# A change to a kernel

A Trainium2 kernel in raw Bass. Each change is traced through the code before it is run; then its result is given, and at the end why.

## The inputs

From the reference program:

~~~python
D_MODEL = 1024
BATCH = 1
SEQ = 256
DEPTH = 2
GLA_HEADS = 4
GLA_DK = 128
GLA_DV = 256
GLA_RANK = 16
GLA_TAU = 16.0
GLA_CHUNK = 64
DIL_PATTERN = ((128, 1), (512, 4), (2048, 16))
DIL_HEADS = 8
DIL_HD = 64
ROPE_THETA = 10000.0
N_EXPERTS = 16
N_GROUPS = 4
EXPERTS_PER_GROUP = N_EXPERTS // N_GROUPS
TOP_K = 2
D_FF = 1024
LN_EPS = 1e-5
RMS_EPS = 1e-6
DN_ALPHA = (2 * DEPTH) ** 0.25
DN_BETA = (8 * DEPTH) ** -0.25
NEG_INF = -1e30
GLA_QK_W = GLA_HEADS * GLA_DK
GLA_V_W = GLA_HEADS * GLA_DV
N_DIL = len(DIL_PATTERN)
DIL_GROUP_W = DIL_HEADS * DIL_HD
N_BRANCH = 2
SPLITS = (GLA_QK_W, GLA_QK_W, GLA_V_W, GLA_V_W, GLA_RANK,
          N_DIL * DIL_GROUP_W, N_DIL * DIL_GROUP_W, N_DIL * DIL_GROUP_W, N_BRANCH * D_MODEL)
V_BLOCKS = (2, 7)
D_IN = sum(SPLITS)
SPLIT_POINTS = tuple(sum(SPLITS[:i + 1]) for i in range(len(SPLITS) - 1))
kernel_name = "hybrid_gla_dilated_gated_moe_deepnorm"
_drawn_inputs = setup_inputs
def setup_inputs(seed: int = 0) -> dict:
    key = jax.random.key(seed)
    ks = jax.random.split(key, 20)
    f32 = jnp.float32
    def nrm(k, shape, scale):
        return jax.random.normal(k, shape, f32) * scale
    x = nrm(ks[0], (BATCH, SEQ, D_MODEL), 1.0)
    offset = jax.random.randint(ks[1], (BATCH, 1), 0, SEQ)
    positions = (offset + jnp.arange(SEQ)[None, :]).astype(jnp.int32)
    col_scale = jnp.concatenate([jnp.full((n,), DN_BETA if i in V_BLOCKS else 1.0, f32)
                                 for i, n in enumerate(SPLITS)])
    w_in = nrm(ks[2], (DEPTH, D_MODEL, D_IN), D_MODEL ** -0.5) * col_scale
    w_alpha_up = nrm(ks[3], (DEPTH, GLA_RANK, GLA_QK_W), GLA_RANK ** -0.5)
    b_alpha = nrm(ks[4], (DEPTH, GLA_QK_W), 0.1)
    gla_norm = 1.0 + nrm(ks[5], (DEPTH, GLA_V_W), 0.02)
    w_gla_o = nrm(ks[6], (DEPTH, GLA_V_W, D_MODEL), GLA_V_W ** -0.5)
    w_att_o = nrm(ks[7], (DEPTH, DIL_GROUP_W, D_MODEL), DIL_GROUP_W ** -0.5)
    w_out = nrm(ks[8], (DEPTH, D_MODEL, D_MODEL), D_MODEL ** -0.5 * DN_BETA)
    ln1_g = 1.0 + nrm(ks[9], (DEPTH, D_MODEL), 0.02)
    ln1_b = nrm(ks[10], (DEPTH, D_MODEL), 0.02)
    w_router = nrm(ks[11], (D_MODEL, N_EXPERTS), D_MODEL ** -0.5)
    b_router = nrm(ks[12], (N_EXPERTS,), 0.01)
    w_e_gate = nrm(ks[13], (DEPTH, N_EXPERTS, D_MODEL, D_FF), D_MODEL ** -0.5)
    w_e_up = nrm(ks[14], (DEPTH, N_EXPERTS, D_MODEL, D_FF), D_MODEL ** -0.5)
    w_e_down = nrm(ks[15], (DEPTH, N_EXPERTS, D_FF, D_MODEL), D_FF ** -0.5 * DN_BETA)
    ln2_g = 1.0 + nrm(ks[16], (DEPTH, D_MODEL), 0.02)
    ln2_b = nrm(ks[17], (DEPTH, D_MODEL), 0.02)
    return {"x": x, "positions": positions, "w_in": w_in, "w_alpha_up": w_alpha_up,
            "b_alpha": b_alpha, "gla_norm": gla_norm, "w_gla_o": w_gla_o, "w_att_o": w_att_o,
            "w_out": w_out, "ln1_g": ln1_g, "ln1_b": ln1_b, "w_router": w_router,
            "b_router": b_router, "w_e_gate": w_e_gate, "w_e_up": w_e_up, "w_e_down": w_e_down,
            "ln2_g": ln2_g, "ln2_b": ln2_b}
def setup_inputs(seed=0):
    import zlib
    import numpy as np
    out = dict(_drawn_inputs(seed))
    spreads = {}
    factors = {}
    for name, (base, spread) in spreads.items():
        noise = np.random.default_rng([zlib.crc32(name.encode()), seed]).standard_normal(out[name].shape)
        drawn = base * np.exp(spread * noise) if base else spread * noise
        out[name] = __import__('jax').numpy.asarray(drawn.astype(out[name].dtype))
    for name, factor in factors.items():
        out[name] = (out[name] * factor).astype(out[name].dtype)
    return out
~~~

## The kernel

This version passes the check below. Parts that the changes do not touch are left out, as marked.

~~~python
from contextlib import ExitStack
import numpy as np
import concourse.bass as bass
from concourse import mybir
F32 = mybir.dt.float32
F16 = mybir.dt.float16
I32 = mybir.dt.int32
U32 = mybir.dt.uint32
ALU = mybir.AluOpType
ACT = mybir.ActivationFunctionType
AX = mybir.AxisListType
P = 128
TOK = 256
TT = TOK // P
DM = 1024
KT = DM // P
DEPTH = 2
HEADS, DK, DV, RANK, TAU = 4, 128, 256, 16, 16.0
CHUNK = 64
NCH = TOK // CHUNK
GROUPS, AH, HD = 3, 8, 64
E, EG, SLOTS = 16, 4, 64
PAIRS = E // 2
FF = 1024
LN_EPS, RMS_EPS = 1e-5, 1e-6
ALPHA = float((2 * DEPTH) ** 0.25)
NEG = -1e30
A_COL = 2 * HEADS * DK + 2 * HEADS * DV
D_COL = A_COL + RANK
RING = 6
CW = 4096
FRONT_CHUNKS = 24
PAIR_CHUNKS = 12
FRONT_ROUNDS = FRONT_CHUNKS // RING
STAGES = 3
PAIR_ROUNDS = PAIR_CHUNKS // STAGES
W_SCALE, X_SCALE = 64.0, 16.0
UNSCALE = 1.0 / (W_SCALE * X_SCALE)
TWO_PI_A = 6.28125
TWO_PI_B = 0.0019350051879882812
TWO_PI_C = float(2 * np.pi - TWO_PI_A - TWO_PI_B)
ROUND = 12582912.0
CONST = {}
# ... lines 44 to 49 left out
CONST_W = _at
# ... lines 51 to 53 left out
    def put(name, v):
        t[:, CONST[name][0]:CONST[name][1]] = v
# ... lines 56 to 77 left out
class Plan:
    def __init__(self, steps):
        self.start, self.size, n = {}, {}, 0
        for name, k in steps:
            assert name not in self.start, name
            self.start[name], self.size[name] = n, k
            n += k
        self.total = n
    def of(self, base):
        return lambda name, k=None: base * self.total + (self.start[name] + (self.size[name] if k is None else k))
UNITS = [(qt, h) for qt in range(TT) for h in range(AH)]
PE_PLAN = Plan(
# ... lines 90 to 104 left out
ACT_PLAN = Plan(
# ... lines 106 to 113 left out
DVE_PLAN = Plan(
# ... lines 115 to 119 left out
    + [(f"yg{j}", 1) for j in range(4)] + [(f"ya{j}", 2) for j in range(4)]
    + [(f"mo{c}{t}", 1) for c in range(2) for t in range(TT)]
    + [("ln1a", 7), ("ln1r", 1), ("ln1n0", 3), ("ln1n1", 3), ("x1T0", 1), ("x1T1", 1), ("xacc", 1)]
    + [("logits", 3), ("gate", 19), ("rank", 2), ("passes", 4), ("x_lo", 1), ("ln2a", 7), ("ln2r", 1), ("ln2n0", 3), ("ln2n1", 3)])
GATHER = [(h, k, part) for h in range(2) for k in range(KT) for part in range(2)]
PE_PASS = Plan([(f"xg{h}{k}{i}", 1) for h, k, i in GATHER] + [(f"g{t}{c}", 1) for t in range(TT) for c in range(2)])
ACT_PASS = Plan([(f"xg{h}{k}{i}", 1) for h, k, i in GATHER[0::2]]
                + [(f"g{t}{c}", 1) for t in range(TT) for c in range(2)])
DVE_PASS = Plan([("S0", 1), ("S1", 1), ("gated", 2)] + [(f"xg{h}{k}{i}", 1) for h, k, i in GATHER[1::2]] + [("next", 1)])
PE_PAIR = Plan([("yT0", 1), ("yT1", 1)] + [(f"y{t}{c}", 1) for t in range(TT) for c in range(2)])
ACT_PAIR = Plan([("silu0", 1), ("hh0", 1), ("silu1", 1), ("yT0", 1), ("hh1", 1), ("yT1", 1), ("yn0", 1), ("yn1", 1)])
DVE_PAIR = Plan([("x", 1), ("h0", 1), ("hl0", 1), ("h1", 1), ("hl1", 1), ("G", 1)]
                + [(f"y{t}{c}", 1) for t in range(TT) for c in range(2)])
PAIR_ORDER = [("gate", 0), ("up", 0), ("gate", 1), ("down", 0), ("up", 1), ("down", 1)]
def build(nc, x, positions, w_in, w_alpha_up, b_alpha, gla_norm, w_gla_o, w_att_o, w_out, ln1_g, ln1_b,
          w_router, b_router, w_e_gate, w_e_up, w_e_down, ln2_g, ln2_b, constants, out):
    with ExitStack() as ctx:
        def sb(name, shape, dt=F32):
            return ctx.enter_context(nc.sbuf_tensor(name, shape, dt))
        def sem(name):
            return ctx.enter_context(nc.semaphore(name))
        ctx.enter_context(nc.allow_non_contiguous_dma("small strided parameter loads"))
        ring = sb("ring", [P, RING, CW])
        x_nat = sb("x_nat", [P, TT, DM])
        xacc = sb("xacc", [P, TT, DM])
# ... lines 145 to 158 left out
        G_pair = sb("G_pair", [P, TOK])
# ... lines 160 to 176 left out
        bank = ctx.enter_context(nc.psum_tensor("bank", [P, 8, 512], F32))
        def part(a, width, pattern=None, **kw):
            v = area[:, a:a + width]
            return v.rearrange(pattern, **kw) if pattern else v
# ... lines 181 to 204 left out
        S = part(8192, 1024).bitcast(F16).rearrange("p (t e s) -> p t e s", t=TT, e=E)
        x_pair = part(9216, 1024).bitcast(F16).rearrange("p (k i s) -> p k i s", k=KT, i=2)
        G = part(10240, 2048, "p (r t) -> p r t", r=PAIRS)
# ... lines 208 to 210 left out
        yT = part(14336, 1024, "p (m j s) -> p m j s", m=8, j=2)
        yn = part(15360, 1024)
        def const(name, rows=P):
            a, b = CONST[name]
            return cst[0:rows, a:b]
# ... lines 216 to 219 left out
        def halves(b):
            return bank[:, b, :].rearrange("p (c t) -> p c t", c=2)
# ... lines 222 to 228 left out
        hi_done = sem("hi_done")
        split_done = sem("split_done")
        expert_done = sem("expert_done")
        x_ready = sem("x_ready")
        zeroed = sem("zeroed")
        rope_done = sem("rope_tables")
        rope_act = sem("rope_tables_act")
        pe_done, act_done, dve_done = sem("pe_done"), sem("act_done"), sem("dve_done")
        pe_pass, act_pass, dve_pass = sem("pe_pass"), sem("act_pass"), sem("dve_pass")
        pe_pair, act_pair, dve_pair = sem("pe_pair"), sem("act_pair"), sem("dve_pair")
        out_done = sem("out_done")
        apart_sem = sem("apart")
        block = ctx.enter_context(nc.Block())
        def apart(eng):
            eng.sem_inc(apart_sem, 1)
        def pass_loop(eng, layer, body, passes_reg):
            before = eng.snap(passes_reg)
            eng.wait_ge(dve_done, DVE_PLAN.of(layer)("passes"))
            apart(eng)
            n = eng.value_load(passes_sb[0:1, 0:1], min_val=1, max_val=TOK // SLOTS)
            with eng.Fori(0, n) as p:
                body(before + p)
            eng.reg_add(passes_reg, passes_reg, n)
# ... lines 252 to 263 left out
        def _(sp):
            passes_reg = sp.alloc_register("sp_passes")
            sp.reg_mov(passes_reg, 0)
            sp.dma_start(x_nat[:, :, :], x[0, :, :].rearrange("(t p) d -> p t d", p=P)).then_inc(setup_landed, 16)
            sp.dma_start(cst[:, :], constants).then_inc(setup_landed, 16)
            with sp.Fori(0, DEPTH) as layer:
                used = sp.snap(passes_reg) * (PAIRS * PAIR_CHUNKS)
                for c, (w, col, width) in enumerate(front):
                    if c < STAGES:
                        sp.wait_ge(split_done, used + (c + 1))
                    elif c < RING:
                        sp.wait_ge(expert_done, used + (c - STAGES + 1))
                    else:
                        sp.wait_ge(chunk_done, layer * FRONT_CHUNKS + (c - RING + 1))
                    src = w[:, bass.ds(layer, 1), :, col:col + width].rearrange("p o k c -> p (o k) c")
                    dst = ring[:, c % RING, :].rearrange("p (k c) -> p k c", c=width)
                    sp.dma_start(dst, src).then_inc(landed[c % RING], 16)
                sp.wait_ge(chunk_done, layer * FRONT_CHUNKS + (FRONT_CHUNKS - STAGES))
                def experts(q):
                    with sp.Fori(0, PAIRS) as pair:
                        n1 = (q * PAIRS + pair) * PAIR_CHUNKS
                        for c in range(PAIR_CHUNKS):
                            kind, j = PAIR_ORDER[c // 2]
                            sp.wait_ge(split_done, n1 + (c + 1))
                            src = expert_v[kind][:, bass.ds(layer * E + pair * 2 + j, 1), :,
                                                 (c % 2) * 512:(c % 2) * 512 + 512].rearrange("p o k c -> p (o k) c")
                            sp.dma_start(ring[:, c % STAGES, :].rearrange("p (k c) -> p k c", c=512), src)\
                              .then_inc(landed[c % STAGES], 16)
                pass_loop(sp, layer, experts, passes_reg)
            sp.wait_ge(x_ready, DEPTH + 1)
            sp.dma_start(out[0, :, :].rearrange("(t p) d -> p t d", p=P), x_nat[:, :, :]).then_inc(out_done, 16)
            sp.wait_ge(out_done, 16)
        @block.gpsimd
        def _(pool):
            pool.dma_start(w_r[:, :, :], w_router.rearrange("(k p) e -> p k e", p=P)).then_inc(router_landed, 16)
            pool.dma_start(b_r[:, :], b_router.rearrange("(o e) -> o e", o=1).partition_broadcast(P)
                           .rearrange("a o e -> a (o e)")).then_inc(router_landed, 16)
            pool.dma_start(cos[:, :].bitcast(I32), positions[0:1, :].partition_broadcast(P)
                           .rearrange("a o e -> a (o e)")).then_inc(router_landed, 16)
            with pool.Fori(0, DEPTH) as layer:
                pool.wait_ge(x_ready, layer + 1)
                apart(pool)
                pool.dma_start(w_a[:, :, :], w_in_v[:, bass.ds(layer, 1), :, A_COL:A_COL + RANK]
                               .rearrange("p o k c -> p (o k) c")).then_inc(small_landed, 16)
                pool.dma_start(w_au[:, :], w_alpha_up[bass.ds(layer, 1), :, :].rearrange("o r c -> (o r) c"))\
                    .then_inc(small_landed, 16)
                pool.dma_start(b_al[:, :], b_alpha[bass.ds(layer, 1), :].rearrange("o (h p) -> p (o h)", p=P))\
                    .then_inc(small_landed, 16)
                pool.dma_start(gnorm[:, :], gla_norm[bass.ds(layer, 1), :].rearrange("o (h p) -> p (o h)", p=P))\
                    .then_inc(small_landed, 16)
                nc.gpsimd.memset(attm, 0.0).then_inc(zeroed, 1)
                pool.dma_start(lnp[:, 0, :], ln1_g[bass.ds(layer, 1), :].partition_broadcast(P)
                               .rearrange("a o e -> a (o e)")).then_inc(ln1_landed, 16)
                pool.dma_start(lnp[:, 1, :], ln1_b[bass.ds(layer, 1), :].partition_broadcast(P)
                               .rearrange("a o e -> a (o e)")).then_inc(ln1_landed, 16)
                pool.wait_ge(dve_done, DVE_PLAN.of(layer)("ln1n1"))
                apart(pool)
                pool.dma_start(lnp[:, 0, :], ln2_g[bass.ds(layer, 1), :].partition_broadcast(P)
                               .rearrange("a o e -> a (o e)")).then_inc(ln2_landed, 16)
                pool.dma_start(lnp[:, 1, :], ln2_b[bass.ds(layer, 1), :].partition_broadcast(P)
                               .rearrange("a o e -> a (o e)")).then_inc(ln2_landed, 16)
        @block.tensor
        def _(pe):
# ... lines 327 to 332 left out
            def transposes(b, sources):
                for i, s in enumerate(sources):
                    mm = pe.transpose(bank[:, b, i * P:(i + 1) * P], s, ident)
                return mm
            with pe.Fori(0, DEPTH) as layer:
                Pn, A, D = PE_PLAN.of(layer), ACT_PLAN.of(layer), DVE_PLAN.of(layer)
                expert_rounds = pe.snap(passes_reg) * (PAIRS * PAIR_ROUNDS)
                def arrived(c):
                    n = layer * FRONT_ROUNDS + (c // RING + 1)
                    if c % RING < STAGES:
                        n = n + expert_rounds
                    pe.wait_ge(landed[c % RING], n * 16)
                def wide(c, width=512):
                    return ring[:, c % RING, :].rearrange("p (k c) -> p k c", c=width)
                def features(b, half, w, col, rhs, kt=KT):
                    for k in range(kt):
                        mm = pe.matmul(bank[:, b, half * TOK:(half + 1) * TOK], w[:, k, col:col + P], rhs[:, k, :],
                                       start=(k == 0), stop=(k == kt - 1))
                    return mm
                def tokens(b, t, w, lhs):
                    for k in range(KT):
                        mm = pe.matmul(bank[:, b, :], lhs[:, k, t * P:(t + 1) * P], w[:, k, :],
                                       start=(k == 0), stop=(k == KT - 1))
                    return mm
# ... lines 357 to 565 left out
                pe.matmul(bank[:, 7, 2 * E:3 * E], ones, sel[:, 0, :], start=True, stop=False)
                pe.matmul(bank[:, 7, 2 * E:3 * E], ones, sel[:, 1, :], start=False, stop=True).then_inc(pe_done, 1)
                def experts(q):
                    AP_, DP = ACT_PASS.of(q), DVE_PASS.of(q)
                    pe.wait_ge(dve_done, D("x_lo"))
                    pe.wait_ge(dve_pass, DP("S1"))
                    last_a, last_d = [None] * 3, [None] * 4
                    na = nd = 0
                    for n, (hf, k, i) in enumerate(GATHER):
# ... lines 575 to 580 left out
                        else:
                            if last_d[nd % 4]:
                                pe.wait_ge(dve_pass, DP(last_d[nd % 4]))
                            b, last_d[nd % 4] = 4 + nd % 4, step
                            nd += 1
# ... lines 586 to 589 left out
                        mm.then_inc(pe_pass, 1)
                    pe.wait_ge(dve_pass, DP("gated"))
                    for t in range(TT):
                        for c in range(2):
                            pe.wait_ge(act_pass, AP_(last_a[na % 3]))
                            transposes(na % 3, [S_gated[:, t, 2 * r:2 * r + 2, :].rearrange("p e s -> p (e s)")
                                                for r in range(4 * c, 4 * c + 4)]).then_inc(pe_pass, 1)
                            last_a[na % 3] = f"g{t}{c}"
                            na += 1
                    pe.wait_ge(act_pass, AP_("g11"))
                    pe.wait_ge(dve_pass, DP("next"))
                    apart(pe)
                    with pe.Fori(0, PAIRS) as pair:
                        r = q * PAIRS + pair
                        AR, DR = ACT_PAIR.of(r), DVE_PAIR.of(r)
                        pe.wait_ge(dve_pair, DR("x"))
                        for c in range(PAIR_CHUNKS):
                            kind, j = PAIR_ORDER[c // 2]
                            b = {"gate": 4, "up": 5, "down": 6}[kind]
                            if c % 2 == 0:
                                if kind == "gate" and j == 1:
                                    pe.wait_ge(act_pair, AR("silu0"))
                                if kind == "down":
                                    pe.wait_ge(dve_pair, DR(f"hl{j}"))
                                    if j == 1:
                                        pe.wait_ge(act_pair, AR("yT0"))
                                if kind == "up" and j == 1:
                                    pe.wait_ge(dve_pair, DR("h0"))
                            pe.wait_ge(split_done, r * PAIR_CHUNKS + (c + 1 + STAGES))
                            w = parts16[c % STAGES]
                            for m in range(4):
                                mo = (c % 2) * 4 + m
                                for k in range(KT):
                                    for n, (wi, xi) in enumerate(((0, 0), (0, 1), (1, 0))):
                                        if kind == "down":
                                            rhs = h16[:, j, xi, k * SLOTS:(k + 1) * SLOTS]
                                        else:
                                            rhs = x_pair[:, k, xi, j * SLOTS:(j + 1) * SLOTS]
                                        mm = pe.matmul(bank[:, b, mo * SLOTS:(mo + 1) * SLOTS],
                                                       w[:, wi, k, m * P:(m + 1) * P], rhs,
                                                       start=(k == 0 and n == 0), stop=(k == KT - 1 and n == 2))
                            mm.then_inc(expert_done, 1)
                        pe.wait_ge(act_pair, AR("yT1"))
                        for c in range(2):
                            transposes([7, 0][c], [yT[:, m, :, :].rearrange("p j s -> p (j s)")
                                                   for m in range(4 * c, 4 * c + 4)]).then_inc(pe_pair, 1)
                        pe.wait_ge(act_pair, AR("yn1"))
                        pe.wait_ge(dve_pair, DR("G"))
                        for t in range(TT):
                            for c in range(2):
                                pe.matmul(bank[:, [1, 2, 3, 7][2 * t + c], :], G_pair[:, t * P:(t + 1) * P],
                                          yn[:, c * 512:(c + 1) * 512], start=True, stop=True).then_inc(pe_pair, 1)
                pass_loop(pe, layer, experts, passes_reg)
        @block.scalar
        def _(act):
            passes_reg = act.alloc_register("act_passes")
            act.reg_mov(passes_reg, 0)
            act.wait_ge(rope_done, 8)
            act.activation(sin[:, :], area[:, 0:TOK], ACT.Sin).then_inc(rope_act, 1)
            act.activation(area[:, 256:512], area[:, 0:TOK], ACT.Abs).then_inc(rope_act, 1)
            act.wait_ge(rope_act, 2)
            act.activation(cos[:, :], area[:, 256:512], ACT.Sin, bias=const("half_pi"), scale=-1.0).then_inc(rope_act, 1)
            with act.Fori(0, DEPTH) as layer:
                Pn, A, D = PE_PLAN.of(layer), ACT_PLAN.of(layer), DVE_PLAN.of(layer)
                def quads(b):
                    return bank[:, b, :].rearrange("p (k t) -> p k t", k=4)
                act.wait_ge(x_ready, layer + 1)
                for t in range(TT):
                    act.wait_ge(pe_done, Pn(f"xT{t}0"))
                    act.activation(xT[:, 0:4, t * P:(t + 1) * P], quads(t), ACT.Copy).then_inc(act_done, 1)
                act.wait_ge(pe_done, Pn("a"))
                act.activation(aT[:, :], bank[0:RANK, 2, 0:TOK], ACT.Copy).then_inc(act_done, 1)
                for h in range(HEADS):
                    act.wait_ge(pe_done, Pn(f"z{h // 2}"))
# ... lines 664 to 667 left out
                act.wait_ge(act_done, A("soft", 1))
                act.activation(lb, lb, ACT.Exp, scale=-1.0).then_inc(act_done, 1)
                act.wait_ge(act_done, A("soft", 2))
                act.activation(lb, lb, ACT.Ln, bias=ones[:, 0:1]).then_inc(act_done, 1)
                act.wait_ge(dve_done, D("scan"))
                act.activation(q_t, lb, ACT.Exp, scale=1.0 / TAU).then_inc(act_done, 1)
                act.activation(k_t, lb, ACT.Exp, scale=-1.0 / TAU).then_inc(act_done, 1)
                act.activation(zb, zb, ACT.Exp, scale=1.0 / TAU).then_inc(act_done, 1)
                n = 0
                for c in range(2):
                    for t in range(TT):
                        act.wait_ge(pe_done, Pn(f"v{c}{t}"))
                        act.activation(v_g[:, t, c * 512:(c + 1) * 512], bank[:, n % 3, :], ACT.Copy).then_inc(act_done, 1)
                        n += 1
                for j in range(4):
# ... lines 683 to 685 left out
                for t in range(TT):
                    act.wait_ge(pe_done, Pn(f"ks{t}"))
                    act.activation(ks_n[:, t, :, :], quads(n % 3), ACT.Copy).then_inc(act_done, 1)
                    n += 1
                for h in range(HEADS):
# ... lines 691 to 695 left out
                for i in range(12):
                    act.wait_ge(pe_done, Pn(f"raw{i}"))
                    if i >= 2:
                        act.wait_ge(dve_done, D(f"rope{i - 2}"))
                    act.activation(raw[:, i % 2, :, :], halves(i % 2), ACT.Copy).then_inc(act_done, 1)
                n = 0
                for g in range(GROUPS):
                    for t in range(TT):
                        act.wait_ge(pe_done, Pn(f"vd{g}{t}"))
                        act.activation(v_d[:, t, g * 512:(g + 1) * 512], bank[:, n % 3, :], ACT.Copy).then_inc(act_done, 1)
                        n += 1
                for i in range(17):
                    if i < 16:
                        w = 3 * (UNITS[i][0] + 1) * P
                        act.wait_ge(dve_done, D(f"sc{i}"))
                        act.activation(prob[:, i % 2, 0:w], prob[:, i % 2, 0:w], ACT.Exp, bias=ntop[:, i:i + 1],
                                       scale=HD ** -0.5, accum_out=psum_l[:, i:i + 1]).then_inc(act_done, 1)
                    if i >= 1:
                        u = i - 1
# ... lines 715 to 721 left out
                for qt in range(TT):
                    act.wait_ge(pe_done, Pn(f"at{qt}"))
                    act.activation(attT[:, :, qt * P:(qt + 1) * P], quads(n % 3), ACT.Copy).then_inc(act_done, 1)
                    n += 1
                for j in range(8):
# ... lines 727 to 731 left out
                for t in range(TT):
                    act.wait_ge(pe_done, Pn(f"x1T{t}0"))
                    act.activation(xT[:, 0:4, t * P:(t + 1) * P], quads(t), ACT.Copy).then_inc(act_done, 1)
                act.wait_ge(dve_done, D("logits"))
                act.activation(e_t[:, :, :], e_t[:, :, :], ACT.Exp).then_inc(act_done, 1)
                act.activation(x16[:, 0, :, :], x_nat[:, :, :], ACT.Copy, scale=X_SCALE).then_inc(act_done, 1)
                def experts(q):
                    PP = PE_PASS.of(q)
                    for n, (hf, k, i) in enumerate(GATHER[0::2]):
                        act.wait_ge(pe_pass, PP(f"xg{hf}{k}{i}"))
                        act.activation(xg[:, k, i, hf * 512:(hf + 1) * 512], bank[:, n % 3, :], ACT.Copy)\
                            .then_inc(act_pass, 1)
                    n = len(GATHER) // 2
                    for t in range(TT):
                        for c in range(2):
                            act.wait_ge(pe_pass, PP(f"g{t}{c}"))
                            act.activation(G[:, 4 * c:4 * c + 4, t * P:(t + 1) * P], quads(n % 3), ACT.Copy)\
                                .then_inc(act_pass, 1)
                            n += 1
                    with act.Fori(0, PAIRS) as pair:
                        r = q * PAIRS + pair
                        n0 = r * PAIR_CHUNKS
                        PR, DR = PE_PAIR.of(r), DVE_PAIR.of(r)
                        def high(c):
                            act.wait_ge(landed[c % STAGES],
                                        ((layer + 1) * FRONT_ROUNDS + r * PAIR_ROUNDS + (c // STAGES + 1)) * 16)
                            act.wait_ge(expert_done, n0 + (c + 1))
                            act.activation(parts16[c % STAGES][:, 0, :, :],
                                           ring[:, c % STAGES, :].rearrange("p (k c) -> p k c", c=512), ACT.Copy,
                                           scale=W_SCALE).then_inc(hi_done, 1)
                        def used(kind, j):
                            act.wait_ge(expert_done, n0 + (2 * PAIR_ORDER.index((kind, j)) + 2 + STAGES))
                        def silu(j):
                            used("gate", j)
                            act.activation(hid[:, j, :], bank[:, 4, :], ACT.Silu, scale=UNSCALE).then_inc(act_pair, 1)
                        def high_h(j):
                            act.wait_ge(dve_pair, DR(f"h{j}"))
                            act.activation(h16[:, j, 0, :], hid[:, j, :], ACT.Copy).then_inc(act_pair, 1)
                        def y_out(j):
                            used("down", j)
                            act.activation(yT[:, :, j, :], bank[:, 6, :].rearrange("p (m s) -> p m s", m=8), ACT.Copy,
                                           scale=UNSCALE).then_inc(act_pair, 1)
                        for c in range(4):
                            high(c)
                        silu(0)
                        high(4)
                        high(5)
                        high_h(0)
                        high(6)
                        high(7)
                        silu(1)
                        high(8)
                        high(9)
                        y_out(0)
                        high(10)
                        high(11)
                        high_h(1)
                        y_out(1)
                        for c in range(2):
                            act.wait_ge(pe_pair, PR(f"yT{c}"))
                            act.activation(yn[:, c * 512:(c + 1) * 512], bank[:, [7, 0][c], :], ACT.Copy)\
                                .then_inc(act_pair, 1)
                pass_loop(act, layer, experts, passes_reg)
                act.wait_ge(dve_done, D("ln2a"))
                act.activation(rstd[:, :], rstd[:, :], ACT.Sqrt).then_inc(act_done, 1)
        @block.vector
        def _(dve):
            V = nc.vector
            passes_reg = dve.alloc_register("dve_passes")
            dve.reg_mov(passes_reg, 0)
            dve.wait_ge(setup_landed, 32)
# ... lines 803 to 807 left out
            dve.wait_ge(rope_done, 2)
            V.tensor_scalar(turns, ang, float(1 / (2 * np.pi)), ROUND, ALU.mult, ALU.add).then_inc(rope_done, 1)
            dve.wait_ge(rope_done, 3)
            V.tensor_scalar(turns, turns, -ROUND, None, ALU.add).then_inc(rope_done, 1)
            for i, c in enumerate((TWO_PI_A, TWO_PI_B, TWO_PI_C)):
                dve.wait_ge(rope_done, 4 + i)
# ... lines 814 to 819 left out
            with dve.Fori(0, DEPTH) as layer:
                Pn, A, D = PE_PLAN.of(layer), ACT_PLAN.of(layer), DVE_PLAN.of(layer)
                def quads(b):
                    return bank[:, b, :].rearrange("p (k t) -> p k t", k=4)
                def own(step, n=None):
                    dve.wait_ge(dve_done, D(step, n))
# ... lines 826 to 861 left out
                for c in range(NCH - 1):
                    for j in range(2):
# ... lines 864 to 866 left out
                        else:
                            own(f"upd{c - 1}{j}")
                            for i in range(2):
                                h = 2 * j + i
                                V.scalar_tensor_tensor(out=state[:, c, h, :], in0=state[:, c - 1, h, :],
                                                       scalar=dec[:, h, c:c + 1], in1=bank[:, 6 + j, i * DV:(i + 1) * DV],
                                                       op0=ALU.mult, op1=ALU.add).then_inc(dve_done, 1)
                dve.wait_ge(act_done, A("r3"))
                dve.wait_ge(small_landed, (layer + 1) * 64)
# ... lines 876 to 881 left out
                for j in range(2):
                    dve.wait_ge(pe_done, Pn(f"ss{j}"))
                    V.tensor_scalar(rms[:, 2 * j:2 * j + 2, :], halves(3 if j == 0 else 2), 1.0 / DV, RMS_EPS,
                                    ALU.mult, ALU.add).then_inc(dve_done, 1)
                for j in range(2):
                    dve.wait_ge(act_done, A(f"rms{j}"))
# ... lines 888 to 904 left out
                def attention_out(qt):
                    dve.wait_ge(act_done, A(f"ex{8 * qt + 7}"))
                    V.reciprocal(rl[:, 8 * qt:8 * qt + 8], psum_l[:, 8 * qt:8 * qt + 8]).then_inc(dve_done, 1)
                    dve.wait_ge(pe_done, Pn(f"pv{8 * qt + 7}"))
                    own(f"an{qt}", 1)
                    V.tensor_tensor(att_n[:, qt, :].rearrange("p (h e) -> p h e", h=AH),
                                    bank[:, 3, :].rearrange("p (h e) -> p h e", h=AH),
                                    rl[:, 8 * qt:8 * qt + 8].unsqueeze(2).to_broadcast([P, AH, HD]), ALU.mult)\
                        .then_inc(dve_done, 1)
# ... lines 914 to 950 left out
                def layer_norm(w, src, params_landed, last_sem):
                    for t in range(TT):
                        for c in range(2):
                            V.bn_stats(stats[:, t, c, :], src[:, t, c * 512:(c + 1) * 512]).then_inc(dve_done, 1)
                    own(w + "a", 4)
                    apart(dve)
                    for t in range(TT):
                        V.bn_aggr(mv[:, t, :], stats[:, t, :, :].rearrange("p c s -> p (c s)")).then_inc(dve_done, 1)
                    own(w + "a", 6)
                    V.tensor_scalar(rstd[:, :], mv[:, :, 1], LN_EPS, None, ALU.add).then_inc(dve_done, 1)
                    dve.wait_ge(act_done, A(w))
                    V.reciprocal(rstd[:, :], rstd[:, :]).then_inc(dve_done, 1)
                    own(w + "r")
                    dve.wait_ge(params_landed, (layer + 1) * 32)
                    for t in range(TT):
                        xv = x_nat[:, t, :]
                        V.tensor_scalar(xv, src[:, t, :], mv[:, t, 0:1], rstd[:, t:t + 1], ALU.subtract, ALU.mult)\
                            .then_inc(dve_done, 1)
                        own(f"{w}n{t}", 1)
                        V.tensor_tensor(xv, xv, lnp[:, 0, :], ALU.mult).then_inc(dve_done, 1)
                        own(f"{w}n{t}", 2)
                        V.tensor_tensor(xv, xv, lnp[:, 1, :], ALU.add).then_inc(dve_done, 1)
                own("mo11")
                layer_norm("ln1", x_nat, ln1_landed, None)
                for t in range(TT):
                    dve.wait_ge(pe_done, Pn(f"x1T{t}1"))
                    V.tensor_copy(xT[:, 4:8, t * P:(t + 1) * P], quads(4 + t)).then_inc(dve_done, 1)
                V.tensor_scalar(xacc[:, :, :], x_nat[:, :, :], ALPHA, None, ALU.mult).then_inc(dve_done, 1)
                two_b = two[:, 0:2].unsqueeze(2).to_broadcast([P, TT, E])
                dve.wait_ge(pe_done, Pn("logits"))
                V.tensor_tensor(e_t[:, :, :], bank[:, 6, 0:TT * E].rearrange("p (t e) -> p t e", t=TT),
                                b_r[:, :].unsqueeze(1).to_broadcast([P, TT, E]), ALU.add).then_inc(dve_done, 1)
                own("logits", 1)
                V.tensor_reduce(two[:, 0:2], e_t[:, :, :], AX.X, ALU.max).then_inc(dve_done, 1)
# ... lines 985 to 989 left out
                def gate_step(ins):
                    ins.then_inc(dve_done, 1)
                def places(v, groups):
                    v4 = v.rearrange("p (g i) -> p g i", i=EG)
                    first = v4.unsqueeze(3).to_broadcast([P, groups, EG, EG])
                    other = v4.unsqueeze(2).to_broadcast([P, groups, EG, EG])
                    a = cmp_a[:, 0:groups * 16].rearrange("p (g i j) -> p g i j", i=EG, j=EG)
                    b = cmp_b[:, 0:groups * 16].rearrange("p (g i j) -> p g i j", i=EG, j=EG)
                    return first, other, a, b
                sel_f = sel[:, :, :].rearrange("p t e -> p (t e)")
                rk_f = rk[:, :, :].rearrange("p t e -> p (t e)")
                for v, groups, dst, limit, base in ((e_f, 8, rk_f, 1.5, 0), (g_s[:, :], 2, g_r[:, :], 0.5, 8)):
# ... lines 1002 to 1011 left out
                    af = cmp_a[:, 0:groups * 16]
                    V.tensor_tensor(af, af, cmp_b[:, 0:groups * 16], ALU.add).then_inc(dve_done, 1)
                    own("gate", base + 4)
                    V.tensor_reduce(dst, af.rearrange("p (c j) -> p c j", j=EG), AX.X, ALU.add).then_inc(dve_done, 1)
                    own("gate", base + 5)
                    V.tensor_scalar(dst, dst, limit, None, ALU.is_lt).then_inc(dve_done, 1)
# ... lines 1018 to 1029 left out
                own("gate", 16)
                V.tensor_reduce(two[:, 2:4], e_t[:, :, :], AX.X, ALU.add).then_inc(dve_done, 1)
                own("gate", 17)
                V.reciprocal(two[:, 0:2], two[:, 2:4]).then_inc(dve_done, 1)
# ... lines 1034 to 1036 left out
                V.scalar_tensor_tensor(out=pm[:, :, :], in0=bank[:, 7, 0:TT * E].rearrange("p (t e) -> p t e", t=TT),
                                       scalar=1.0, in1=sel[:, :, :], op0=ALU.add, op1=ALU.mult).then_inc(dve_done, 1)
                own("rank", 1)
                V.tensor_scalar(pm[:, :, :], pm[:, :, :], -1.0, None, ALU.add).then_inc(dve_done, 1)
                V.tensor_reduce(lim[:, 0:1], bank[0:1, 7, 2 * E:3 * E], AX.X, ALU.max).then_inc(dve_done, 1)
                own("passes", 1)
                V.tensor_scalar(lim[:, 1:4], const("limits", 1), lim[:, 0:1], None, ALU.is_lt).then_inc(dve_done, 1)
                own("passes", 2)
                V.tensor_reduce(lim[:, 0:1], lim[:, 1:4], AX.X, ALU.add).then_inc(dve_done, 1)
                own("passes", 3)
                V.tensor_scalar(passes_sb[:, :], lim[:, 0:1], 1.0, None, ALU.add).then_inc(dve_done, 1)
                dve.wait_ge(act_done, A("x_hi"))
                V.scalar_tensor_tensor(out=x16[:, 1, :, :], in0=x_nat[:, :, :], scalar=X_SCALE, in1=x16[:, 0, :, :],
                                       op0=ALU.mult, op1=ALU.subtract).then_inc(dve_done, 1)
                def experts(q):
                    PP, DP = PE_PASS.of(q), DVE_PASS.of(q)
                    for t in range(TT):
                        V.tensor_tensor(S[:, t, :, :], const("slot").unsqueeze(1).to_broadcast([P, E, SLOTS]),
                                        pm[:, t, :].unsqueeze(2).to_broadcast([P, E, SLOTS]), ALU.is_equal)\
                            .then_inc(dve_pass, 1)
                    dve.wait_ge(dve_pass, DP("S1"))
                    for t in range(TT):
                        V.tensor_tensor(S_gated[:, t, :, :], S[:, t, :, :],
                                        comb[:, t, :].unsqueeze(2).to_broadcast([P, E, SLOTS]), ALU.mult)\
                            .then_inc(dve_pass, 1)
                    for n, (hf, k, i) in enumerate(GATHER[1::2]):
                        dve.wait_ge(pe_pass, PP(f"xg{hf}{k}{i}"))
                        V.tensor_copy(xg[:, k, i, hf * 512:(hf + 1) * 512], bank[:, 4 + n % 4, :]).then_inc(dve_pass, 1)
                    V.tensor_scalar(pm[:, :, :], pm[:, :, :], float(-SLOTS), None, ALU.add).then_inc(dve_pass, 1)
                    dve.wait_ge(act_pass, ACT_PASS.of(q)("g11"))
                    dve.wait_ge(dve_pass, DP("next"))
                    apart(dve)
                    with dve.Fori(0, PAIRS) as pair:
                        r = q * PAIRS + pair
                        n0 = r * PAIR_CHUNKS
                        PR, AR, DR = PE_PAIR.of(r), ACT_PAIR.of(r), DVE_PAIR.of(r)
                        def low(c):
                            dve.wait_ge(hi_done, n0 + (c + 1))
                            w = parts16[c % STAGES]
                            V.scalar_tensor_tensor(out=w[:, 1, :, :],
                                                   in0=ring[:, c % STAGES, :].rearrange("p (k c) -> p k c", c=512),
                                                   scalar=W_SCALE, in1=w[:, 0, :, :], op0=ALU.mult,
                                                   op1=ALU.subtract).then_inc(split_done, 1)
                        def hidden(j):
                            dve.wait_ge(expert_done, n0 + (2 * PAIR_ORDER.index(("up", j)) + 2 + STAGES))
                            dve.wait_ge(act_pair, AR(f"silu{j}"))
                            V.scalar_tensor_tensor(out=hid[:, j, :], in0=bank[:, 5, :], scalar=UNSCALE * X_SCALE,
                                                   in1=hid[:, j, :], op0=ALU.mult, op1=ALU.mult).then_inc(dve_pair, 1)
                        def low_h(j):
                            dve.wait_ge(act_pair, AR(f"hh{j}"))
                            V.tensor_tensor(h16[:, j, 1, :], hid[:, j, :], h16[:, j, 0, :], ALU.subtract)\
                                .then_inc(dve_pair, 1)
                        V.tensor_copy(x_pair.rearrange("p k i s -> p (k i) s"),
                                      xg.rearrange("p k i s -> p (k i) s")[:, :, bass.ds(pair * (2 * SLOTS), 2 * SLOTS)])\
                            .then_inc(dve_pair, 1)
                        for c in range(5):
                            low(c)
                        hidden(0)
                        low(5)
                        low_h(0)
                        for c in range(6, 11):
                            low(c)
                        hidden(1)
                        low(11)
                        low_h(1)
                        V.tensor_copy(G_pair[:, :], G[:, bass.ds(pair, 1), :].rearrange("p o t -> p (o t)"))\
                            .then_inc(dve_pair, 1)
                        dve.wait_ge(dve_pair, DR("G"))
                        for t in range(TT):
                            for c in range(2):
                                dve.wait_ge(pe_pair, PR(f"y{t}{c}"))
                                xv = xacc[:, t, c * 512:(c + 1) * 512]
                                V.tensor_tensor(xv, xv, bank[:, [1, 2, 3, 7][2 * t + c], :], ALU.add)\
                                    .then_inc(dve_pair, 1)
                    dve.wait_ge(dve_pair, DVE_PAIR.of(q * PAIRS + (PAIRS - 1))("y11"))
                    apart(dve)
                pass_loop(dve, layer, experts, passes_reg)
                layer_norm("ln2", xacc, ln2_landed, None)
                own("ln2n1")
                V.memset(stats[:, :, :, :], 0.0).then_inc(x_ready, 1)
_INS = ["x", "positions", "w_in", "w_alpha_up", "b_alpha", "gla_norm", "w_gla_o", "w_att_o", "w_out", "ln1_g", "ln1_b",
        "w_router", "b_router", "w_e_gate", "w_e_up", "w_e_down", "ln2_g", "ln2_b"]
def kernel(**inputs):
    import concourse.bacc as bacc
# ... lines 1121 to 1123 left out
    for name in _INS + ["constants"]:
        a = constant_table() if name == "constants" else np.ascontiguousarray(inputs[name])
        arrays[f"in_{name}"] = a
        args.append(nc.dram_tensor(f"in_{name}", a.shape, mybir.dt.from_np(a.dtype), kind="ExternalInput").ap())
    out = nc.dram_tensor("out_0", (1, TOK, DM), F32, kind="ExternalOutput").ap()
# ... lines 1129 to 1132 left out
~~~

## The check

Each version is built for the chip and then run in the instruction-level simulator with its race detector on. The run must end, and the outputs must be finite and agree with the reference within bounds. A version can fail by a data race, a semaphore race, a deadlock, NaN or inf, wrong values, a read of memory that it has not written, or a refusal by the build. The simulator fills memory that was never written with NaN and refuses most reads of bytes that still belong to an earlier tile.

## Change 1, to the kernel above

~~~diff
--- before.py
+++ after.py
@@ -126,10 +126,11 @@
 ACT_PASS = Plan([(f"xg{h}{k}{i}", 1) for h, k, i in GATHER[0::2]]
                 + [(f"g{t}{c}", 1) for t in range(TT) for c in range(2)])
 DVE_PASS = Plan([("S0", 1), ("S1", 1), ("gated", 2)] + [(f"xg{h}{k}{i}", 1) for h, k, i in GATHER[1::2]] + [("next", 1)])
-PE_PAIR = Plan([("yT0", 1), ("yT1", 1)] + [(f"y{t}{c}", 1) for t in range(TT) for c in range(2)])
-ACT_PAIR = Plan([("silu0", 1), ("hh0", 1), ("silu1", 1), ("yT0", 1), ("hh1", 1), ("yT1", 1), ("yn0", 1), ("yn1", 1)])
-DVE_PAIR = Plan([("x", 1), ("h0", 1), ("hl0", 1), ("h1", 1), ("hl1", 1), ("G", 1)]
-                + [(f"y{t}{c}", 1) for t in range(TT) for c in range(2)])
+ACT_PAIR = Plan([("silu0", 1), ("hh0", 1), ("silu1", 1), ("yT0", 1), ("hh1", 1)])
+DVE_PAIR = Plan([("x", 1), ("h0", 1), ("hl0", 1), ("h1", 1), ("hl1", 1)])
+PE_TAIL = Plan([("yT0", 1), ("yT1", 1)] + [(f"y{t}{c}", 1) for t in range(TT) for c in range(2)])
+ACT_TAIL = Plan([("yT1", 1), ("yn0", 1), ("yn1", 1)])
+DVE_TAIL = Plan([("G", 1)] + [(f"y{t}{c}", 1) for t in range(TT) for c in range(2)])
 PAIR_ORDER = [("gate", 0), ("up", 0), ("gate", 1), ("down", 0), ("up", 1), ("down", 1)]
 def build(nc, x, positions, w_in, w_alpha_up, b_alpha, gla_norm, w_gla_o, w_att_o, w_out, ln1_g, ln1_b,
           w_router, b_router, w_e_gate, w_e_up, w_e_down, ln2_g, ln2_b, constants, out):
@@ -235,7 +236,8 @@
         rope_act = sem("rope_tables_act")
         pe_done, act_done, dve_done = sem("pe_done"), sem("act_done"), sem("dve_done")
         pe_pass, act_pass, dve_pass = sem("pe_pass"), sem("act_pass"), sem("dve_pass")
-        pe_pair, act_pair, dve_pair = sem("pe_pair"), sem("act_pair"), sem("dve_pair")
+        act_pair, dve_pair = sem("act_pair"), sem("dve_pair")
+        pe_tail, act_tail, dve_tail = sem("pe_tail"), sem("act_tail"), sem("dve_tail")
         out_done = sem("out_done")
         apart_sem = sem("apart")
         block = ctx.enter_context(nc.Block())
@@ -599,8 +601,21 @@
                     pe.wait_ge(act_pass, AP_("g11"))
                     pe.wait_ge(dve_pass, DP("next"))
                     apart(pe)
+                    def y_to_slots(tail):
+                        pe.wait_ge(act_tail, ACT_TAIL.of(tail)("yT1"))
+                        for c in range(2):
+                            transposes([7, 0][c], [yT[:, m, :, :].rearrange("p j s -> p (j s)")
+                                                   for m in range(4 * c, 4 * c + 4)]).then_inc(pe_tail, 1)
+                    def scatter(tail):
+                        pe.wait_ge(act_tail, ACT_TAIL.of(tail)("yn1"))
+                        pe.wait_ge(dve_tail, DVE_TAIL.of(tail)("G"))
+                        for t in range(TT):
+                            for c in range(2):
+                                pe.matmul(bank[:, [1, 2, 3, 7][2 * t + c], :], G_pair[:, t * P:(t + 1) * P],
+                                          yn[:, c * 512:(c + 1) * 512], start=True, stop=True).then_inc(pe_tail, 1)
                     with pe.Fori(0, PAIRS) as pair:
                         r = q * PAIRS + pair
+                        tail = q * (PAIRS + 1) + pair
                         AR, DR = ACT_PAIR.of(r), DVE_PAIR.of(r)
                         pe.wait_ge(dve_pair, DR("x"))
                         for c in range(PAIR_CHUNKS):
@@ -629,16 +644,13 @@
                                                        w[:, wi, k, m * P:(m + 1) * P], rhs,
                                                        start=(k == 0 and n == 0), stop=(k == KT - 1 and n == 2))
                             mm.then_inc(expert_done, 1)
-                        pe.wait_ge(act_pair, AR("yT1"))
-                        for c in range(2):
-                            transposes([7, 0][c], [yT[:, m, :, :].rearrange("p j s -> p (j s)")
-                                                   for m in range(4 * c, 4 * c + 4)]).then_inc(pe_pair, 1)
-                        pe.wait_ge(act_pair, AR("yn1"))
-                        pe.wait_ge(dve_pair, DR("G"))
-                        for t in range(TT):
-                            for c in range(2):
-                                pe.matmul(bank[:, [1, 2, 3, 7][2 * t + c], :], G_pair[:, t * P:(t + 1) * P],
-                                          yn[:, c * 512:(c + 1) * 512], start=True, stop=True).then_inc(pe_pair, 1)
+                            if c == 1:
+                                y_to_slots(tail)
+                            if c == 2:
+                                scatter(tail)
+                    last = q * (PAIRS + 1) + PAIRS
+                    y_to_slots(last)
+                    scatter(last)
                 pass_loop(pe, layer, experts, passes_reg)
         @block.scalar
         def _(act):
@@ -748,10 +760,22 @@
                             act.activation(G[:, 4 * c:4 * c + 4, t * P:(t + 1) * P], quads(n % 3), ACT.Copy)\
                                 .then_inc(act_pass, 1)
                             n += 1
+                    def y_out(done, j, signal):
+                        act.wait_ge(expert_done, done)
+                        act.activation(yT[:, :, j, :], bank[:, 6, :].rearrange("p (m s) -> p m s", m=8), ACT.Copy,
+                                       scale=UNSCALE).then_inc(signal, 1)
+                    def slots_out(tail):
+                        for c in range(2):
+                            act.wait_ge(pe_tail, PE_TAIL.of(tail)(f"yT{c}"))
+                            act.activation(yn[:, c * 512:(c + 1) * 512], bank[:, [7, 0][c], :], ACT.Copy)\
+                                .then_inc(act_tail, 1)
+                    act.wait_ge(dve_pass, DVE_PASS.of(q)("next"))
+                    apart(act)
                     with act.Fori(0, PAIRS) as pair:
                         r = q * PAIRS + pair
                         n0 = r * PAIR_CHUNKS
-                        PR, DR = PE_PAIR.of(r), DVE_PAIR.of(r)
+                        tail = q * (PAIRS + 1) + pair
+                        DR = DVE_PAIR.of(r)
                         def high(c):
                             act.wait_ge(landed[c % STAGES],
                                         ((layer + 1) * FRONT_ROUNDS + r * PAIR_ROUNDS + (c // STAGES + 1)) * 16)
@@ -767,12 +791,12 @@
                         def high_h(j):
                             act.wait_ge(dve_pair, DR(f"h{j}"))
                             act.activation(h16[:, j, 0, :], hid[:, j, :], ACT.Copy).then_inc(act_pair, 1)
-                        def y_out(j):
-                            used("down", j)
-                            act.activation(yT[:, :, j, :], bank[:, 6, :].rearrange("p (m s) -> p m s", m=8), ACT.Copy,
-                                           scale=UNSCALE).then_inc(act_pair, 1)
-                        for c in range(4):
+                        for c in range(2):
                             high(c)
+                        y_out(n0 + STAGES, 1, act_tail)
+                        high(2)
+                        slots_out(tail)
+                        high(3)
                         silu(0)
                         high(4)
                         high(5)
@@ -782,15 +806,12 @@
                         silu(1)
                         high(8)
                         high(9)
-                        y_out(0)
+                        y_out(n0 + (2 * PAIR_ORDER.index(("down", 0)) + 2 + STAGES), 0, act_pair)
                         high(10)
                         high(11)
                         high_h(1)
-                        y_out(1)
-                        for c in range(2):
-                            act.wait_ge(pe_pair, PR(f"yT{c}"))
-                            act.activation(yn[:, c * 512:(c + 1) * 512], bank[:, [7, 0][c], :], ACT.Copy)\
-                                .then_inc(act_pair, 1)
+                    y_out((q * PAIRS + PAIRS) * PAIR_CHUNKS + STAGES, 1, act_tail)
+                    slots_out(q * (PAIRS + 1) + PAIRS)
                 pass_loop(act, layer, experts, passes_reg)
                 act.wait_ge(dve_done, D("ln2a"))
                 act.activation(rstd[:, :], rstd[:, :], ACT.Sqrt).then_inc(act_done, 1)
@@ -1063,13 +1084,22 @@
                         dve.wait_ge(pe_pass, PP(f"xg{hf}{k}{i}"))
                         V.tensor_copy(xg[:, k, i, hf * 512:(hf + 1) * 512], bank[:, 4 + n % 4, :]).then_inc(dve_pass, 1)
                     V.tensor_scalar(pm[:, :, :], pm[:, :, :], float(-SLOTS), None, ALU.add).then_inc(dve_pass, 1)
+                    V.memset(G_pair[:, :], 0.0).then_inc(dve_tail, 1)
+                    def add_y(tail):
+                        for t in range(TT):
+                            for c in range(2):
+                                dve.wait_ge(pe_tail, PE_TAIL.of(tail)(f"y{t}{c}"))
+                                xv = xacc[:, t, c * 512:(c + 1) * 512]
+                                V.tensor_tensor(xv, xv, bank[:, [1, 2, 3, 7][2 * t + c], :], ALU.add)\
+                                    .then_inc(dve_tail, 1)
                     dve.wait_ge(act_pass, ACT_PASS.of(q)("g11"))
                     dve.wait_ge(dve_pass, DP("next"))
                     apart(dve)
                     with dve.Fori(0, PAIRS) as pair:
                         r = q * PAIRS + pair
                         n0 = r * PAIR_CHUNKS
-                        PR, AR, DR = PE_PAIR.of(r), ACT_PAIR.of(r), DVE_PAIR.of(r)
+                        tail = q * (PAIRS + 1) + pair
+                        AR, DR = ACT_PAIR.of(r), DVE_PAIR.of(r)
                         def low(c):
                             dve.wait_ge(hi_done, n0 + (c + 1))
                             w = parts16[c % STAGES]
@@ -1094,21 +1124,17 @@
                         hidden(0)
                         low(5)
                         low_h(0)
+                        add_y(tail)
+                        V.tensor_copy(G_pair[:, :], G[:, bass.ds(pair, 1), :].rearrange("p o t -> p (o t)"))\
+                            .then_inc(dve_tail, 1)
                         for c in range(6, 11):
                             low(c)
                         hidden(1)
                         low(11)
                         low_h(1)
-                        V.tensor_copy(G_pair[:, :], G[:, bass.ds(pair, 1), :].rearrange("p o t -> p (o t)"))\
-                            .then_inc(dve_pair, 1)
-                        dve.wait_ge(dve_pair, DR("G"))
-                        for t in range(TT):
-                            for c in range(2):
-                                dve.wait_ge(pe_pair, PR(f"y{t}{c}"))
-                                xv = xacc[:, t, c * 512:(c + 1) * 512]
-                                V.tensor_tensor(xv, xv, bank[:, [1, 2, 3, 7][2 * t + c], :], ALU.add)\
-                                    .then_inc(dve_pair, 1)
-                    dve.wait_ge(dve_pair, DVE_PAIR.of(q * PAIRS + (PAIRS - 1))("y11"))
+                    last = q * (PAIRS + 1) + PAIRS
+                    add_y(last)
+                    dve.wait_ge(dve_tail, DVE_TAIL.of(last)("y11"))
                     apart(dve)
                 pass_loop(dve, layer, experts, passes_reg)
                 layer_norm("ln2", xacc, ln2_landed, None)
~~~

### Trace

1. The diff, hunk by hunk.
- Plans: `PE_PAIR` goes. `ACT_PAIR` shrinks from 8 to 5 steps and `DVE_PAIR` from 10 to 5. New are `PE_TAIL` (6), `ACT_TAIL` (3) and `DVE_TAIL` (5).
- Semaphores: `pe_pair` goes; `pe_tail`, `act_tail`, `dve_tail` are new.
- PE: helpers `y_to_slots` (banks 7, 0) and `scatter` (banks 1, 2, 3, 7) run after chunks 1 and 2, and once more after the loop, with index `q*9 + pair`.
- ACT: `y_out(…, 1, …)` after `high(1)`, `slots_out` after `high(2)`, an added wait on `next`, and both again after the loop.
- DVE: `memset(G_pair)`, `add_y` and the G copy after `low_h(0)`, and `add_y(last)` after the loop.

2. Counts. On DVE, pass q=0 starts with the memset, giving `dve_tail` = 1 = G of tail 0. Pair 0's `add_y(0)` gives 2..5, and its copy gives 6 = G of tail 1. Pair 3 runs 17..20, then 21 = G of tail 4. Pair 7 runs 37..40, then 41 = G of tail 8. `add_y(8)` ends at 45 = 9*5. In pass 1 the memset gives 46, as `DVE_TAIL.of(9)("G")` asks. ACT makes 3 per tail in the order yT1, yn0, yn1. PE makes 6 per tail. All agree.

3. Pair plans. ACT increments `act_pair` in the order silu0, hh0, silu1, yT0, hh1, as listed. DVE's order x, h0, hl0, h1, hl1 matches too. Each new semaphore is raised by a single engine, so no foreign increment can meet these waits.

4. Data pairing. G copied in pair p is used at tail p+1. At that tail yT j=1 comes from pair p's down 1, and yT j=0 from its `y_out(…, 0, act_pair)`. Pair 7 lands in tail 8. The mapping holds.

5. Can PE and ACT lock? ACT runs high 0, high 1, y_out, high 2, slots_out, high 3. PE chunk 1 needs low(1), hence high(1). `y_to_slots` then needs yT1, already issued by ACT without a PE tail wait. `slots_out` needs the two transposes, which follow chunk 1. Chunk 2 needs high(2), issued before `slots_out`. `scatter` needs yn1. high(3) then follows. DVE reaches `add_y` after low_h(0), which needs up 0 (chunk 3) and hh0; ACT issues both after tail work that waits only on PE. PE's down 0 wait on hl0 is raised before `add_y`. After the loop the chain is ACT y_out, PE transposes, ACT copies, PE scatter, DVE add. No cycle.

6. Does y_out read a finished bank 6? `expert_done` carries an offset of 3: chunk c of pair r gives 12r+c+4. Chunk 11 gives 12r+15 = n0 of the next pair + `STAGES`. That closes it. The last call waits 12*(8q+8)+3, the same formula.

7. Tail 0 of a pass: what does y_out read? `expert_done` = n0+3 is already met. Bank 6 last held gather output. The added `act.wait_ge(dve_pass, DVE_PASS.of(q)("next"))` follows DVE's reads of banks 4..7, which follow PE's writes. So bank 6 holds finite gathered values and nothing writes it: PE's next write there is chunk 6, past `y_to_slots`, which waits for yT1.

8. The same dummy tail transposes yT j=0, which no `y_out` has written in the layer's first pass. The bytes are `area` words 14336..15359, alternate runs of 64. G_pair is zero, so finite leftovers add nothing, while NaN would spread through 0*NaN into xacc. Whether the front wrote those words depends on left-out buffer definitions. The front reuses `area` heavily (q_t, k_t, v_g, state, v_d, prob, raw), but coverage cannot be shown from print. Finite fp16 pairs read as fp32 remain finite. This stays the unresolved place.

9. WAR on G_pair. The copy in pair p follows `add_y(tail)`, whose last wait is y11, so scatter's matmuls have read G_pair. The memset of pass 1 follows the explicit wait for y11 of the last tail. Memset to copy is ordered through PE's wait on G.

10. WAR on G. Pair 7's copy (value 41) is awaited by PE's `scatter(last)` before PE starts next-pass transposes, whose completion ACT needs before writing G.

11. The removed block took the waits on yT1, yn1 and y** at pair end. What did they protect?
- x_pair: DVE's next copy follows `hidden(1)`, which waits for up 1 (chunk 9); down reads h16 instead.
- bank 4: PE's next gate 0 waits for x, after DVE waited silu1.
- bank 5: the x wait covers h1.
- hid: silu(0) and silu(1) follow PE chunks issued after the x wait, so hl0 and hl1 are past.
- h16 j=1: ACT's next high_h(1) needs h1, after `expert_done` values beyond the old down 1.

12. yT j=0: ACT's rewrite in pair r waits for down 0, and ACT already waited `yT1` of `pe_tail`, so the transposes have read it. yn: `slots_out` waits for transposes that follow the previous scatter; the Trainium skill's TensorE page says matmuls complete in program order.

13. Bank 7. `scatter` writes it after yn1, so ACT's read is over. The next `y_to_slots` writes it while `add_y(tail-1)` read it for y11: is that ordered? PE's explicit wait on `dve_tail` comes only in `scatter`. But PE waited `dve_pair` x of this pair, raised by a DVE instruction queued after `add_y(tail-1)`. The last tail has hl1 in the same role. The Trainium skill's PSUM page calls VectorE's queue strict FIFO, and its vector page has the next op not starting until the pipe empties unless it runs unheld. Five lows, hidden, low_h and x lie between, several gated on later PE chunks. An earlier read outlasting all these is not credible, though the order rests on DVE in-order completion.

14. Banks 1, 2, 3: `scatter(tail)` waits for G of this tail, whose count includes all y adds of the previous one. xacc: each `add_y` waits for `pe_tail`, itself after that G value, so the previous adds have landed.

15. Pass end. DVE waits y11 of `last` before S of the next pass, and PE gathers only after S1, so banks 1, 2, 7 are free. Bank 0 was read before yn1, bank 6 before yT1, both awaited by PE. ln2 reads xacc after the same wait.

16. Legality: PSUM reads by ACT and DVE only, one PSUM input per `tensor_tensor`, fp32 matmul into one bank, memset of an SBUF fp32 tile. No printed use of `pe_pair` or `PR` survives outside `experts`; ACT's `PR` is still needed nowhere. Two more semaphores are small against the 256 on the core, of which some are reserved.

17. Weighing: the schedule, counts and reuse close. The riskiest access is the dummy tail's read of yT j=0, neutralised by `V.memset(G_pair[:, :], 0.0)` provided the leftovers are finite; second is bank 7, closed by `pe.wait_ge(dve_pair, DR("x"))`. The forecast is a pass, with NaN from the first dummy tail as the main alternative.

Verdict before the run: it passes the check (chance of passing: 77 in 100).

### Result

The version passed the check.

## Why change 1 passed

A near version failed with a data race:

~~~text
PsumBankConflict: PSUM bank conflict (core 0): Activation READ(bank) and the earlier DVE READ(bank) both use PSUM bank 6, partitions 0-31, and nothing orders them: the earlier instruction is DVE instruction #219 and engine Activation is only synchronized with DVE instructions through #216.
Prior Instruction I-5061 : DVE TensorCopy wait:S[pe_pass]>=R[DVE_tmp_5058] out=[dt.float16@area_set+13824:[[32768, 128], [1, 512]]] in=[dt.float32@bank_set+3072:[[4096, 128], [1, 512]]]  update:S[dve_pass]++1
[cut]
~~~

From that version to this one:

~~~diff
--- before.py
+++ after.py
@@ -770,4 +770,6 @@
                             act.activation(yn[:, c * 512:(c + 1) * 512], bank[:, [7, 0][c], :], ACT.Copy)\
                                 .then_inc(act_tail, 1)
+                    act.wait_ge(dve_pass, DVE_PASS.of(q)("next"))
+                    apart(act)
                     with act.Fori(0, PAIRS) as pair:
                         r = q * PAIRS + pair
~~~

The weakest place is the first tail of a pass. The change moves ACT's `y_out(n0 + STAGES, 1, act_tail)` to just after `high(1)`, so ACT reads bank 6 before any down matmul of that pass. Its wait on `expert_done` for n0+3 is already met there and says nothing about the gather, whose results DVE copies out of banks 4 to 7 by `bank[:, 4 + n % 4, :]`.

`act.wait_ge(dve_pass, DVE_PASS.of(q)("next"))` closes this. `next` is the last of 21 increments, so all 16 gather copies have completed by then.

The near version lacks only that wait and `apart(act)`. Its message names Activation's read of bank 6 against DVE #219, a TensorCopy that increments `dve_pass`, with Activation synchronized through #216. That likely fits PE's bank reuse: the sixteenth DVE gather waits for the twelfth copy, and the bank 6 copy meant is the fifteenth, three later.

In the earlier passing kernel ACT's first bank 6 read waited for down 0 matmuls, which PE issued only after its own wait on `next`. The deciding rule, that two engines may not access one bank unordered, reads included, stands in the message and agrees with the Trainium skill's PSUM page.

On a chip. No chip run of this version is shown, and a pass in the simulator leaves that open.

The trace in hindsight. The forecast was right. Step 7 decided it: it tied `y_out`'s early read of bank 6 to the added wait on `next`, though it stressed the finiteness of the contents more than the collision of two readers. Step 13 is false in "Five lows, hidden, low_h and x lie between": six lows lie there, low(6) to low(10) and low(11), and the copy into G_pair as well. Its conclusion stands. Step 5 is false in "ACT issues both": ACT issues hh0, but up 0 is PE's work, chunks 2 and 3, and chunk 3 follows `scatter(tail)` in PE's order. Its finding of no cycle stands. Step 8 rested on left-out lines for who wrote yT j=0 before the dummy tail; the pass settles, for the simulator, that no NaN or unwritten read arose there.

To carry over. When a loop's last step is deferred into the next trip, check the first trip's dummy run: its PSUM read may now come before the waits that once ordered it after another engine's reads of the same bank.
